# Layer-0 input norm: sum of squares moved to split fp32r matmuls, its hooks re-timed in the first projection, and weight-split lookahead adjusted

A Trainium2 kernel in Tile, reviewed for correctness before it was run.

## The reference

~~~python
import math
import jax, jax.numpy as jnp
from jax import lax
import numpy as np
D_MODEL = 1024
BATCH = 1
SEQ = 256
DEPTH = 2
DEC_BATCH = 8
DEC_SEQ = 1
PAST_LEN = 256
PAGE_SIZE = 128
HEAD_DIM = 64
MIX_WIDTH = D_MODEL
A_HEADS = (MIX_WIDTH // 2) // HEAD_DIM
A_WIDTH = A_HEADS * HEAD_DIM
B_WIDTH = MIX_WIDTH - A_WIDTH
B_GROUPS = 4
B_GROUP_DIM = B_WIDTH // B_GROUPS
CHUNK = 128
MOBA_BLOCK = 256
MOBA_TOPK = 3
ROPE_THETA = 500000.0
ROPE_DIMS = HEAD_DIM // 4
C_HEADS = (MIX_WIDTH // 2) // HEAD_DIM
C_WIDTH = C_HEADS * HEAD_DIM
D_WIDTH = MIX_WIDTH - C_WIDTH
POOL_WINDOWS = (2, 4, 8, 16)
POOL_GROUPS = len(POOL_WINDOWS)
POOL_GROUP_DIM = D_WIDTH // POOL_GROUPS
POOL_STATE = max(POOL_WINDOWS) - 1
Q_BLOCK = 128
D_FF = ((8 * D_MODEL // 3 + 255) // 256) * 256
CONV_W = 3
EPS = 1e-6
kernel_name = "moba_gmlp_stickbreaking_pool_convffn_step"
def rmsnorm(x, g):
    xf = x.astype(jnp.float32)
    y = xf * lax.rsqrt(jnp.mean(xf * xf, axis=-1, keepdims=True) + EPS)
    return (y * g).astype(x.dtype)
def layer_norm(x, g):
    xf = x.astype(jnp.float32)
    mu = jnp.mean(xf, axis=-1, keepdims=True)
    xc = xf - mu
    y = xc * lax.rsqrt(jnp.mean(xc * xc, axis=-1, keepdims=True) + EPS)
    return (y * g).astype(x.dtype)
def rope_partial(x, pos):
    half = ROPE_DIMS // 2
    inv_freq = ROPE_THETA ** (-(jnp.arange(half, dtype=jnp.float32) * 2.0 / ROPE_DIMS))
    ang = pos.astype(jnp.float32)[:, None] * inv_freq[None, :]
    cos = jnp.cos(ang)[None, :, None, :]
    sin = jnp.sin(ang)[None, :, None, :]
    xf = x.astype(jnp.float32)
    x1, x2, rest = xf[..., :half], xf[..., half:ROPE_DIMS], xf[..., ROPE_DIMS:]
    out = jnp.concatenate([x1 * cos - x2 * sin, x2 * cos + x1 * sin, rest], axis=-1)
    return out.astype(x.dtype)
def gather_pages(cache, page_table):
    g = cache[page_table]
    db, npg, pg = g.shape[0], g.shape[1], g.shape[2]
    return g.reshape(db, npg * pg, *g.shape[3:])
def moba_attention(q, k, v, q_pos):
    B, Tq, H, dh = q.shape
    L = k.shape[1]
    nb = -(-L // MOBA_BLOCK)
    pad = nb * MOBA_BLOCK - L
    kb = jnp.pad(k, ((0, 0), (0, pad), (0, 0), (0, 0))).reshape(B, nb, MOBA_BLOCK, H, dh)
    vb = jnp.pad(v, ((0, 0), (0, pad), (0, 0), (0, 0))).reshape(B, nb, MOBA_BLOCK, H, dh)
    kmean = jnp.mean(kb.astype(jnp.float32), axis=2)
    topk = min(MOBA_TOPK, nb)
    qb = Q_BLOCK if Tq % Q_BLOCK == 0 else Tq
    nqb = Tq // qb
    qs = q.reshape(B, nqb, qb, H, dh).transpose(0, 1, 3, 2, 4).reshape(B * nqb, H, qb, dh)
    ps = q_pos.reshape(nqb, qb)
    bidx = jnp.repeat(jnp.arange(B, dtype=jnp.int32), nqb)
    jidx = jnp.tile(jnp.arange(nqb, dtype=jnp.int32), B)
    scale = HEAD_DIM ** -0.5
    blk_off = jnp.arange(MOBA_BLOCK, dtype=jnp.int32)
    def one(args):
        qh, bi, ji = args
        pos = ps[ji]
        kbh = kb[bi].transpose(2, 0, 1, 3)
        vbh = vb[bi].transpose(2, 0, 1, 3)
        own = pos // MOBA_BLOCK
        gate = jnp.einsum('hqd,nhd->hqn', qh.astype(jnp.float32), kmean[bi])
        past = jnp.arange(nb)[None, None, :] < own[None, :, None]
        gate = jnp.where(past, gate, -jnp.inf)
        _, top = lax.top_k(gate, topk)
        top_ok = jnp.arange(topk)[None, None, :] < own[None, :, None]
        sel = jnp.concatenate([top, jnp.broadcast_to(own[None, :, None], (H, qb, 1))], axis=-1)
        ok = jnp.concatenate([jnp.broadcast_to(top_ok, (H, qb, topk)), jnp.ones((H, qb, 1), bool)], axis=-1)
        ks = jax.vmap(lambda kh, ih: kh[ih])(kbh, sel)
        vs = jax.vmap(lambda vh, ih: vh[ih])(vbh, sel)
        kpos = sel[..., None] * MOBA_BLOCK + blk_off
        mask = ok[..., None] & (kpos <= pos[None, :, None, None])
        s = jnp.einsum('hqd,hqjsd->hqjs', qh, ks).astype(jnp.float32) * scale
        s = jnp.where(mask, s, -jnp.inf)
        p = jax.nn.softmax(s.reshape(H, qb, -1), axis=-1).reshape(s.shape)
        return jnp.einsum('hqjs,hqjsd->qhd', p.astype(vs.dtype), vs)
    out = lax.map(one, (qs, bidx, jidx))
    return out.reshape(B, Tq, H, dh)
def stick_breaking_attention(q, k, v, q_pos):
    B, Tq, H, dh = q.shape
    L = k.shape[1]
    qb = Q_BLOCK if Tq % Q_BLOCK == 0 else Tq
    nqb = Tq // qb
    qs = q.reshape(B, nqb, qb, H, dh).transpose(1, 0, 2, 3, 4)
    ps = q_pos.reshape(nqb, qb)
    kpos = jnp.arange(L, dtype=jnp.int32)
    scale = HEAD_DIM ** -0.5
    def one(args):
        qh, pos = args
        z = jnp.einsum('bqhd,bkhd->bhqk', qh, k).astype(jnp.float32) * scale
        before = kpos[None, :] < pos[:, None]
        log_keep = jnp.where(before, jax.nn.log_sigmoid(-z), 0.0)
        later = lax.cumsum(log_keep, axis=3, reverse=True) - log_keep
        w = jnp.where(before, jnp.exp(jax.nn.log_sigmoid(z) + later), 0.0)
        return jnp.einsum('bhqk,bkhd->bqhd', w.astype(v.dtype), v)
    out = lax.map(one, (qs, ps))
    return out.transpose(1, 0, 2, 3, 4).reshape(B, Tq, H, dh)
def spatial_gating(u, v, sgu_w, sgu_b):
    B, T, _ = v.shape
    c = min(T, CHUNK)
    nc = T // c
    w = jnp.tril(sgu_w[:, :c, :c])
    vg = v.reshape(B, nc, c, B_GROUPS, B_GROUP_DIM)
    f = jnp.einsum('gts,bnsgd->bntgd', w, vg) + sgu_b[:, :c].T[None, None, :, :, None]
    return u * f.reshape(B, T, B_WIDTH)
def pool_mixer(u_prev, u_new, pos, pool_w, pool_scale):
    B, T, _ = u_new.shape
    P = u_prev.shape[1]
    u_all = jnp.concatenate([u_prev, u_new], axis=1).astype(jnp.float32)
    cs = jnp.pad(jnp.cumsum(u_all, axis=1), ((0, 0), (1, 0), (0, 0)))
    end = cs[:, P + 1:P + 1 + T]
    parts = []
    for g, w in enumerate(POOL_WINDOWS):
        sl = slice(g * POOL_GROUP_DIM, (g + 1) * POOL_GROUP_DIM)
        start = cs[:, P + 1 - w:P + 1 - w + T, sl]
        cnt = jnp.minimum(pos + 1, w).astype(jnp.float32)[None, :, None]
        parts.append((end[..., sl] - start) / cnt)
    pooled = jnp.concatenate(parts, axis=-1) - u_new.astype(jnp.float32)
    pooled = pooled.astype(u_new.dtype).reshape(B, T, POOL_GROUPS, POOL_GROUP_DIM)
    mixed = jnp.einsum('btgc,gcd->btgd', pooled, pool_w).reshape(B, T, D_WIDTH)
    return mixed * pool_scale
def moba_gmlp_mixer(x, pos, past_kv, norm_g, w_in, sgu_gain, sgu_w, sgu_b, w_out):
    B, T, _ = x.shape
    h = rmsnorm(x, norm_g)
    z = h @ w_in
    q, k, v, bu, bv = jnp.split(z, [A_WIDTH, 2 * A_WIDTH, 3 * A_WIDTH, 3 * A_WIDTH + B_WIDTH], axis=-1)
    q = rope_partial(q.reshape(B, T, A_HEADS, HEAD_DIM), pos)
    k = rope_partial(k.reshape(B, T, A_HEADS, HEAD_DIM), pos)
    v = v.reshape(B, T, A_HEADS, HEAD_DIM)
    new_kv = jnp.stack([k, v], axis=2)
    if past_kv is None:
        k_all, v_all = k, v
    else:
        k_all = jnp.concatenate([past_kv[:, :, 0], k], axis=1)
        v_all = jnp.concatenate([past_kv[:, :, 1], v], axis=1)
    a = moba_attention(q, k_all, v_all, pos).reshape(B, T, A_WIDTH)
    bvn = layer_norm(jax.nn.gelu(bv), sgu_gain)
    b_out = spatial_gating(jax.nn.gelu(bu), bvn, sgu_w, sgu_b)
    y = jnp.concatenate([a, b_out], axis=-1) @ w_out
    return x + y, new_kv, bvn
def sb_pool_mixer(x, pos, past_kv, pool_prev, norm_g, w_in, pool_w, pool_scale, w_out):
    B, T, _ = x.shape
    h = rmsnorm(x, norm_g)
    z = h @ w_in
    q, k, v, u = jnp.split(z, [C_WIDTH, 2 * C_WIDTH, 3 * C_WIDTH], axis=-1)
    q = q.reshape(B, T, C_HEADS, HEAD_DIM)
    k = k.reshape(B, T, C_HEADS, HEAD_DIM)
    v = v.reshape(B, T, C_HEADS, HEAD_DIM)
    new_kv = jnp.stack([k, v], axis=2)
    if past_kv is None:
        k_all, v_all = k, v
    else:
        k_all = jnp.concatenate([past_kv[:, :, 0], k], axis=1)
        v_all = jnp.concatenate([past_kv[:, :, 1], v], axis=1)
    c_out = stick_breaking_attention(q, k_all, v_all, pos).reshape(B, T, C_WIDTH)
    d_out = pool_mixer(pool_prev, u, pos, pool_w, pool_scale)
    new_pool = jnp.concatenate([pool_prev, u], axis=1)[:, -POOL_STATE:]
    y = jnp.concatenate([c_out, d_out], axis=-1) @ w_out
    return x + y, new_kv, new_pool
def conv_ffn(x, prev, norm_g, w_gate, w_up, conv_w, conv_b, w_down):
    T = x.shape[1]
    h = rmsnorm(x, norm_g)
    g = h @ w_gate
    g_all = jnp.concatenate([prev, g], axis=1)
    gc = sum(conv_w[i] * g_all[:, i:i + T] for i in range(CONV_W)) + conv_b
    a = jax.nn.gelu(gc) * (h @ w_up)
    return x + a @ w_down, g_all[:, -(CONV_W - 1):]
def setup_inputs(seed: int = 0) -> dict:
    key = jax.random.key(seed)
    ks = jax.random.split(key, 32)
    f32 = jnp.float32
    nrm = lambda k, shape, s: jax.random.normal(k, shape, f32) * s
    n_pages = PAST_LEN // PAGE_SIZE
    n_used = DEC_BATCH * n_pages
    n_phys = n_used + n_used // 4
    perm = jax.random.permutation(ks[0], n_phys)
    page_table = perm[:n_used].reshape(DEC_BATCH, n_pages).astype(jnp.int32)
    in0 = 3 * A_WIDTH + 2 * B_WIDTH
    in1 = 3 * C_WIDTH + D_WIDTH
    return {
        "x_prompt": nrm(ks[1], (BATCH, SEQ, D_MODEL), 1.0),
        "x_sample": nrm(ks[2], (DEC_BATCH, DEC_SEQ, D_MODEL), 1.0),
        "cache_l0_kv": nrm(ks[3], (n_phys, PAGE_SIZE, 2, A_HEADS, HEAD_DIM), 1.0),
        "cache_l1_kv": nrm(ks[4], (n_phys, PAGE_SIZE, 2, C_HEADS, HEAD_DIM), 1.0),
        "page_table": page_table,
        "state_l1_pool": nrm(ks[5], (DEC_BATCH, POOL_STATE, D_WIDTH), 1.0),
        "state_ffn_conv": nrm(ks[6], (DEPTH, DEC_BATCH, CONV_W - 1, D_FF), 1.0),
        "l0_norm": 1.0 + nrm(ks[7], (D_MODEL,), 0.02),
        "l0_w_in": nrm(ks[8], (D_MODEL, in0), D_MODEL ** -0.5),
        "l0_sgu_gain": 1.0 + nrm(ks[9], (B_WIDTH,), 0.02),
        "l0_sgu_w": nrm(ks[10], (B_GROUPS, CHUNK, CHUNK), CHUNK ** -0.5),
        "l0_sgu_b": 1.0 + nrm(ks[11], (B_GROUPS, CHUNK), 0.1),
        "l0_w_out": nrm(ks[12], (MIX_WIDTH, D_MODEL), MIX_WIDTH ** -0.5),
        "l1_norm": 1.0 + nrm(ks[13], (D_MODEL,), 0.02),
        "l1_w_in": nrm(ks[14], (D_MODEL, in1), D_MODEL ** -0.5),
        "l1_pool_w": nrm(ks[15], (POOL_GROUPS, POOL_GROUP_DIM, POOL_GROUP_DIM), POOL_GROUP_DIM ** -0.5),
        "l1_pool_scale": 1.0 + nrm(ks[16], (D_WIDTH,), 0.1),
        "l1_w_out": nrm(ks[17], (MIX_WIDTH, D_MODEL), MIX_WIDTH ** -0.5),
        "ffn_norm": 1.0 + nrm(ks[18], (DEPTH, D_MODEL), 0.02),
        "ffn_w_gate": nrm(ks[19], (DEPTH, D_MODEL, D_FF), D_MODEL ** -0.5),
        "ffn_w_up": nrm(ks[20], (DEPTH, D_MODEL, D_FF), D_MODEL ** -0.5),
        "ffn_conv_w": nrm(ks[21], (DEPTH, CONV_W, D_FF), CONV_W ** -0.5),
        "ffn_conv_b": nrm(ks[22], (DEPTH, D_FF), 0.02),
        "ffn_w_down": nrm(ks[23], (DEPTH, D_FF, D_MODEL), D_FF ** -0.5),
        "final_norm": 1.0 + nrm(ks[24], (D_MODEL,), 0.02),
    }
def reference(x_prompt, x_sample, cache_l0_kv, cache_l1_kv, page_table, state_l1_pool, state_ffn_conv,
              l0_norm, l0_w_in, l0_sgu_gain, l0_sgu_w, l0_sgu_b, l0_w_out,
              l1_norm, l1_w_in, l1_pool_w, l1_pool_scale, l1_w_out,
              ffn_norm, ffn_w_gate, ffn_w_up, ffn_conv_w, ffn_conv_b, ffn_w_down, final_norm):
    pos_p = jnp.arange(SEQ, dtype=jnp.int32)
    pos_s = PAST_LEN + jnp.arange(DEC_SEQ, dtype=jnp.int32)
    past0 = gather_pages(cache_l0_kv, page_table)
    past1 = gather_pages(cache_l1_kv, page_table)
    bp = x_prompt.shape[0]
    pool_zero = jnp.zeros((bp, POOL_STATE, D_WIDTH), x_prompt.dtype)
    conv_zero = jnp.zeros((bp, CONV_W - 1, D_FF), x_prompt.dtype)
    xp, xs = x_prompt, x_sample
    conv_p, conv_s = [], []
    for layer in range(DEPTH):
        if layer % 2 == 0:
            xp, kv0_p, _ = moba_gmlp_mixer(xp, pos_p, None, l0_norm, l0_w_in, l0_sgu_gain, l0_sgu_w, l0_sgu_b, l0_w_out)
            xs, kv0_s, sgu_v_s = moba_gmlp_mixer(xs, pos_s, past0, l0_norm, l0_w_in, l0_sgu_gain, l0_sgu_w, l0_sgu_b, l0_w_out)
        else:
            xp, kv1_p, pool_p = sb_pool_mixer(xp, pos_p, None, pool_zero, l1_norm, l1_w_in, l1_pool_w, l1_pool_scale, l1_w_out)
            xs, kv1_s, pool_s = sb_pool_mixer(xs, pos_s, past1, state_l1_pool, l1_norm, l1_w_in, l1_pool_w, l1_pool_scale, l1_w_out)
        xp, cp = conv_ffn(xp, conv_zero, ffn_norm[layer], ffn_w_gate[layer], ffn_w_up[layer], ffn_conv_w[layer], ffn_conv_b[layer], ffn_w_down[layer])
        xs, cs = conv_ffn(xs, state_ffn_conv[layer], ffn_norm[layer], ffn_w_gate[layer], ffn_w_up[layer], ffn_conv_w[layer], ffn_conv_b[layer], ffn_w_down[layer])
        conv_p.append(cp)
        conv_s.append(cs)
    y_prompt = rmsnorm(xp, final_norm)
    y_sample = rmsnorm(xs, final_norm)
    ffn_conv_p = jnp.stack(conv_p, axis=0)
    ffn_conv_s = jnp.stack(conv_s, axis=0)
    return (y_prompt, y_sample, kv0_p, kv0_s, sgu_v_s, kv1_p, kv1_s, pool_p, pool_s, ffn_conv_p, ffn_conv_s)
_drawn_inputs = setup_inputs
def setup_inputs(seed=0):
    import zlib
    import numpy as np
    out = dict(_drawn_inputs(seed))
    spreads = {}
    factors = {'l0_sgu_gain': 2.974, 'l1_norm': 2.681, 'ffn_conv_b': 4.341, 'final_norm': 2.851}
    for name, (base, spread) in spreads.items():
        noise = np.random.default_rng([zlib.crc32(name.encode()), seed]).standard_normal(out[name].shape)
        drawn = base * np.exp(spread * noise) if base else spread * noise
        out[name] = __import__('jax').numpy.asarray(drawn.astype(out[name].dtype))
    for name, factor in factors.items():
        out[name] = (out[name] * factor).astype(out[name].dtype)
    return out
~~~

## The kernel before

This version passed the check below.

Parts that the change does not touch are left out, as marked.

~~~python
from contextlib import ExitStack
import numpy as np
import concourse.bass as bass
import concourse.tile as tile
from concourse import mybir
from concourse._compat import with_exitstack
F32 = mybir.dt.float32
F32R = mybir.dt.float32r
BF16 = mybir.dt.bfloat16
I32 = mybir.dt.int32
AF = mybir.ActivationFunctionType
ALU = mybir.AluOpType
AX = mybir.AxisListType
PSUM = bass.MemoryType.PSUM
P = 128
D = 1024
KD = D // P
SEQ = 256
NS = 8
T = SEQ + NS
TP = 272
WP = 144
X0 = 7
W0 = 2
HD = 64
NH = 8
PAST = 256
PAGE = 128
NPG = PAST // PAGE
NPHYS = 20
DFF = 2816
NF = DFF // P
EPS = 1e-6
MMB = 4
KQ, MQ = 5, 6
WARM = 15
NEG = -1e30
SCALE = HD ** -0.5
POOLW = (2, 4, 8, 16)
NST = 15
# ... lines 41 to 67 left out
_PHASES = _phases()
_NB = sum(len(o) for _, o in _PHASES)
C8 = 6
_CHUNKS = [8] * C8 + [16] * ((_NB - 8 * C8) // 16)
assert sum(_CHUNKS) == _NB
_COLS = {"in0": {"q": 0, "k": 4, "v": 8, "bu": 12, "bv": 16}, "in1": {"q": 0, "k": 4, "v": 8, "u": 12}}
# ... lines 74 to 102 left out
_FIRST = [((0, 2), (0, 1)), ((2, 6), (1, 1)), ((6, 8), (1, 2)), ((8, 12), (2, 2)), ((12, 16), (2, 3)), ((16, 20), (3, 4)), ((20, 24), (4, 5)), ((0, 0), (5, 8))]
# ... lines 104 to 114 left out
_VEC = {}
# ... lines 116 to 122 left out
_NVEC = _vec_layout()
_CST = {}
def _consts():
# ... lines 126 to 137 left out
    C, S = np.ones((P, T), f), np.zeros((P, T), f)
# ... lines 139 to 143 left out
    _EDGE = np.zeros((P, 384), f)
    _EDGE[r[1:], r[1:]], _EDGE[r, 2 * P + r] = 1, 1
    _ROPE = np.ascontiguousarray(np.concatenate([C, S], 1))
# ... lines 147 to 153 left out
    add("icnt", np.concatenate([np.tile((f(1) / np.minimum(np.arange(16) + 1, w).astype(f))[None, :], (P, 1)) for w in POOLW], 1))
    return np.ascontiguousarray(np.concatenate(parts, 1))
_CST_ARR = _consts()
_INS = [
# ... lines 158 to 162 left out
_OUTS = [
# ... lines 164 to 168 left out
def tile_decoder_step(ctx: ExitStack, tc: tile.TileContext, a):
    nc = tc.nc
    v, s, g = nc.vector, nc.scalar, nc.gpsimd
    fixed = [False]
    class TensorE:
        @staticmethod
        def keep(i):
            return tc.keep_in_program_order(i) if fixed[0] else i
        def matmul(self, *x, **k):
            return self.keep(nc.tensor.matmul(*x, **k))
        def transpose(self, *x, **k):
            return self.keep(nc.tensor.transpose(*x, **k))
    pe = TensorE()
    con = ctx.enter_context(tc.tile_pool(name="con", bufs=1))
    rawp = ctx.enter_context(tc.tile_pool(name="rawp", bufs=3))
    gap0 = ctx.enter_context(tc.tile_pool(name="gap0", bufs=1))
    wsh = ctx.enter_context(tc.tile_pool(name="wsh", bufs=4))
    gap1 = ctx.enter_context(tc.tile_pool(name="gap1", bufs=1))
    wsl = ctx.enter_context(tc.tile_pool(name="wsl", bufs=4))
    gap2 = ctx.enter_context(tc.tile_pool(name="gap2", bufs=1))
    up = ctx.enter_context(tc.tile_pool(name="up", bufs=24))
    pp = ctx.enter_context(tc.tile_pool(name="pp", bufs=5))
    sm = ctx.enter_context(tc.tile_pool(name="sm", bufs=3))
    drp = ctx.enter_context(tc.tile_pool(name="drp", bufs=1, space=bass.MemoryType.DRAM))
    psm = ctx.enter_context(tc.tile_pool(name="psm", bufs=MMB, space=PSUM))
    psa = ctx.enter_context(tc.tile_pool(name="psa", bufs=8 - MMB, space=PSUM))
    def f4(name, shape=(P, 4, T), dt=F32):
        return up.tile(list(shape), dt, tag="u", name=name)
# ... lines 197 to 200 left out
    def at(name):
        return psa.tile([P, 512], F32, tag="at", name=name)
    X = con.tile([P, KD, T], F32, name="X")
    VEC = con.tile([P, _NVEC], F32, name="VEC")
    CST = con.tile([P, _CST_ARR.shape[1]], F32, name="CST")
    PT = con.tile([1, NS * NPG], I32, name="PT")
    CSTATE = con.tile([P, 2, 2, NF, NS], F32, name="CSTATE")
    C0 = con.tile([P, 2, NF, NS], F32, name="C0")
    PALL = con.tile([P, 4, NS, 16], F32, name="PALL")
    def mmb(name):
        return psm.tile([P, 512], F32, tag="mm", name=name)
# ... lines 212 to 217 left out
    chunk_of, off = {}, 0
    coff = []
    for ci, c in enumerate(_CHUNKS):
        coff.append(off)
        for t in range(off // 8, (off + c) // 8):
            chunk_of[t] = ci
        off += c
    NT = _NB // 8
    raws, splits = {}, {}
    def late(dst, src):
        tc.keep_in_program_order(nc.sync.dma_start(dst, src))
    gap0.tile([P, 32], F32, name="gap0")
    gap1.tile([P, 48], F32, name="gap1")
    gap2.tile([P, 40], F32, name="gap2")
    def wtiles(tt):
        return [p.tile([P, 8, WP], F32R, tag=f"w{x}", name=f"w{x}{tt}")[:, :, W0:W0 + P] for p, x in ((wsh, "h"), (wsl, "l"))]
    def by_block(w):
        return w.rearrange("p (b c) -> p b c", c=P)
    def raw(ci):
        if ci not in raws:
            n = _CHUNKS[ci] * P
            r = f4(f"raw{ci}", (P, n)) if ci < C8 else rawp.tile([P, n], F32, tag="raw", name=f"raw{ci}")
            o = (coff[ci] - NB1) * P * P
            raws[ci] = r
            late(r, a["w"][o:o + P * n].rearrange("(p f) -> p f", p=P))
        return raws[ci]
    LOOK = {19: 1, 21: 2, 105: 2, 106: 2, 107: 2, 108: 1, 109: 1, 110: 0, 111: 2}
    NEAR = (3, 5, 10, 12, 15, 16, 17, 18)
    turned = {}
    pos = [0]
    R0 = []
    def split(t):
        if t == 2:
            raw(7)
        for tt in range(len(splits), min(t + (2 if t in NEAR else LOOK.get(t, 3)), NT - 1) + 1):
            ci = chunk_of[tt]
            for c in range(ci, min(ci + 3, len(_CHUNKS))):
                raw(c)
            o = (tt * 8 - coff[ci]) * P
            src = by_block(raws[ci][:, o:o + 8 * P])
            h, l = splits[tt] = wtiles(tt)
            i = s.activation(h, src, AF.Copy)
            turned["wh", tt] = i
            if R0 and tt < 9:
                behind(i, last[0])
            if tt == 17:
                behind(i, turned["a", 3])
            if tt == 18:
                behind(i, turned["mu"])
            if tt == 19:
                behind(i, turned["sgu"])
            if tt == 21:
                behind(i, turned["high", 1])
            if tt == 24:
                behind(i, turned["osam"])
            if tt == 20:
                behind(i, turned["ob"])
            i = v.tensor_tensor(l, src, h.bitcast(F32), ALU.subtract)
            if tt == 6:
                behind(i, summed)
            if tt == 13:
                behind(i, turned["k", 1])
            if tt == 18:
                behind(i, turned["bv"])
            if tt == 21:
                behind(i, turned["bu", 3])
            if tt == 110:
                behind(i, turned["v", 2])
            if tt == 112:
                behind(i, turned["v", 3])
            if tt == 111:
                behind(i, turned["w", 3])
                behind(i, turned["v", 3])
            if tt == 108:
                behind(i, turned["z", 3])
                behind(i, turned["k", 3])
            if tt in (15, 16):
                behind(i, turned["p", 2 * tt - 29])
        return splits[t]
    spare = (4, 5, 48)
    def run(order, rhs, evac, hooks=None, ahead=None):
# ... lines 299 to 303 left out
        for m, k in order:
# ... lines 305 to 308 left out
            if m not in ps:
                ps[m] = at(f"mm{i}") if i in spare else psm.tile([P, 512], F32, tag="mm", name=f"mm{i}")
                first = True
                if ahead and m[1] == KD - 2:
                    e = m[0], KD - 1
                    ps[e] = psm.tile([P, 512], F32, tag="mm", name=f"mm{i}_ahead")
                    ahead(ps[e][:, :T])
            else:
                first = False
            left[m] -= 1
            o = ps[m][:, :T]
            xh, xl = rhs(m, k)
            end = left[m] == 0
            held = bool(ahead) and m[1] == KD - 1
            three = [lambda f, o=o, w=w[:, c, :], x=x, e=e, s=held: pe.matmul(o, w, x, start=f, stop=e, skip_group_check=s)
                     for w, x, e in (((h, xh, False), (h, xl, False), (l, xh, end)) if i < 48 else ((l, xh, False), (h, xl, False), (h, xh, end)))]
            if i < MQ * KQ:
                some.append((three, first))
                if i + 1 in (2, 6, 8, 12, 16, 20, 24, 28, 30):
                    for j in range(3):
                        for f, b in some:
                            tc.keep_in_program_order(f[j](b and j == 0))
                    some.clear()
            else:
                for j, f in enumerate(three):
                    f(first and j == 0)
            if left[m] == 0:
                evac(m, o)
            n += 1
            while hooks and n >= round(8 * (hooks[0][0] + 1)):
                for f in hooks.pop(0)[1]:
                    f()
# ... lines 341 to 345 left out
    CS = f4("ropecs", (P, 2, T))
    tc.keep_in_program_order(s.preload_act_table_set("natural_log_exp_and_others"))
    first, o = [], 0
    for i in range(len(_FIRST)):
        g_, w_, x_ = _first_cols(i)
        n = g_ + w_ + x_
        r = f4(f"xw{i}", (P, n))
        tc.keep_in_program_order(nc.sync.dma_start(r, a["xw"][o:o + P * n].rearrange("(p f) -> p f", p=P)))
        o += P * n
        first.append((r[:, :g_], r[:, g_:g_ + w_], r[:, g_ + w_:].rearrange("p (m t) -> p m t", t=T) if x_ else None))
    tc.keep_in_program_order(s.dma_start(PT, a["pt"]))
    for c in (3, 4):
        raw(c)
# ... lines 359 to 365 left out
    GAIN = first[0][0]
    xin = [x[:, i, :] for _, _, x in first if x is not None for i in range(x.shape[1])]
    pw = at("warm")
    unit = [nc.const_aps.tensor(1.0, (P, n), BF16) for n in (1, 256)]
    def busy():
        tc.keep_in_program_order(pe.matmul(pw[:1, :256], unit[0], unit[1], start=True, stop=True))
    for i in range(WARM):
        busy()
    ident = cst("ident")
    ones = con.tile([P, P], F32, name="ones")
    g.memset(ones, 1.0)
    onesr = con.tile([P, P], F32R, name="onesr")
    epst = con.tile([P, 1], F32, name="epst")
    g.memset(epst, EPS)
    def operand_tile(dst, m, src, gain, pin=False):
        h, l = dst[0][:, m % 4, :], dst[1][:, m % 4, :]
        i = s.activation(h, src, AF.Copy, scale=gain)
        j = v.scalar_tensor_tensor(l, src, gain, h.bitcast(F32), ALU.mult, ALU.subtract)
        if pin:
            tc.keep_in_program_order(i)
            tc.keep_in_program_order(j)
    class Norm:
        def __init__(self, name):
            self.name, self.acc = name, None
        def add(self, m):
            q = sm.tile([P, T], F32, tag="sq", name=f"sq_{self.name}{m}")
            s.activation(q, X[:, m, :], AF.Square)
            if self.acc is None:
                self.acc = q
            elif m == 1:
                n = sm.tile([P, T], F32, tag="acc", name=f"acc_{self.name}", bufs=2)
                g.tensor_tensor(n, self.acc, q, ALU.add)
                self.acc = n
            else:
                g.tensor_tensor(self.acc, self.acc, q, ALU.add)
        def split(self):
            self.hl = [sm.tile([P, T], F32R, tag=f"n{x}", name=f"n{x}_{self.name}", bufs=1) for x in "hl"]
            halves(*self.hl, self.acc)
        def finish(self):
            return rstd_of(self.hl, 1.0 / D, self.name, w=onesr)
    def rstd_of(parts, scale, name, pin=False, bank=None, w=None):
        p = (bank or at)(f"ns_{name}")
        for i, x in enumerate(parts):
            mm = pe.matmul(p[:, :T], ones if w is None else w, x, start=i == 0, stop=i == len(parts) - 1)
            if pin:
                tc.keep_in_program_order(mm)
        R = sm.tile([P, T], F32, tag="R", name=f"R_{name}", bufs=2)
        s.activation(R, p[:, :T], AF.Ln, bias=epst, scale=scale)
        last[0] = turned[name] = s.activation(R, R, AF.Exp, scale=-0.5)
        return R
    last = [None]
    def behind(i, j):
        tc.add_manual_dep(i.ins, j.ins.name, mybir.DependencyInfo(mybir.DependencyClass.NoSync, mybir.DependencyReason.DATA), reason="order")
    def halves(h, l, src):
        s.activation(h, src, AF.Copy)
        return v.tensor_tensor(l, src, h.bitcast(F32), ALU.subtract)
    def page_list(cache, name):
        tiles, todo = [], []
        def load(i):
            if i % NPG == 0:
                tiles.append(f4(f"{name}_{i}", (P, NPG, 512)))
            late(tiles[i // NPG][:, i % NPG, :], cache[bass.ds(regs[i], 1), :, :].rearrange("o p f -> (o p) f"))
        return tiles, [lambda i=i: load(i) for i in range(NS * NPG)]
    def drip_of(todo, n):
        def f():
            for _ in range(min(n, len(todo))):
                todo.pop(0)()
        return f
    def sample_z(name):
        qz = f4(f"qz_{name}", (P, 4, NS, 32))
        g.memset(qz, 0.0)
        return qz
    def sample_q(qz, q4, copy):
        flat = qz.rearrange("p t s c -> p t (s c)")
# ... lines 440 to 443 left out
    def sample_score(ps, qz, kt, seqs):
        for sq in seqs:
            for t in range(4):
                pe.matmul(ps[32 * t:32 * t + 32, :PAST].rearrange("p (g k) -> p g k", g=NPG), qz[:, t, sq, :],
                          kt[sq][:, :, t * P:(t + 1) * P], start=sq == 0, stop=sq == NS - 1, skip_group_check=True)
    def to_pz(src, fn):
        for pg in range(NPG):
# ... lines 451 to 453 left out
    def sample_av(st, pz, vtiles, gr, name):
        if gr == 0:
            st["pv"] = at(f"pv_{name}")
        pv = st["pv"]
        for pg in range(NPG):
            for j in range(4):
                sq = 4 * gr + j
                pe.matmul(pv[32 * j:32 * j + 32, :], pz[:, pg, sq, :], vtiles[sq][:, pg, :],
                          start=gr == 0 and pg == 0, stop=gr == 1 and pg == NPG - 1, skip_group_check=True)
        if gr == 1:
            s.activation(st["msk"], pv, AF.Copy)
    def sample_av_of(st, pz, vtiles, gr, name):
        return lambda: sample_av(st, pz, vtiles, gr, name)
    def sample_out(msk, name):
        po = at(f"po_{name}")
        for t in range(4):
            pe.transpose(po[:, 126 * t:126 * t + P], msk[:, t * P:(t + 1) * P], ident)
        return [(64 * c, 4 * gr, po[64 * c:64 * c + 64, 8 * gr + c::32].rearrange("p (t s) -> p t s", s=4)) for gr in range(2) for c in range(2)]
    PZ = con.tile([P, NPG, NS, 32], F32, name="PZ")
    g.memset(PZ, 0.0)
    qz0 = sample_z("l0")
    def v_pair(vt, src, t, name, bank=None):
        p = (bank or at)(f"vtp_{name}{t}")
        for kb in range(2):
            pe.transpose(p[:, kb * P:(kb + 1) * P], src[:, kb * P:(kb + 1) * P], ident)
        turned[name, t] = s.activation(vt[:, :, t * P:(t + 1) * P], p[:, :2 * P].rearrange("p (b d) -> p b d", b=2), AF.Copy)
    def av(pav, vt, w0, w1, h):
        o = pav[64 * (h % 2):64 * (h % 2) + 64, :SEQ]
        o0 = o if len(w0.shape) == 2 else o.rearrange("p (c i b) -> p c i b", c=2, i=4)
        pe.matmul(o0, vt(0, h), w0, start=True, stop=False)
        pe.matmul(o[:, P:], vt(1, h), w1, start=False, stop=True)
    def flat(z):
        return z.rearrange({4: "p j x y -> p (j x y)", 5: "p j x y z -> p (j x y z)"}[len(z.shape)])
    class Turn:
# ... lines 488 to 494 left out
        def write(self):
            self.far = drp.tile([P, 1024], F32, tag=self.name, name=f"{self.name}_far")
# ... lines 497 to 512 left out
    class Hooks(dict):
        def at(self, n, f, *args):
            self.setdefault(n, []).append(lambda: f(*args))
    def conv_prep(l):
        cw = vec("cw")
        w = lambda i: cw[:, (l * 3 + i) * NF:(l * 3 + i + 1) * NF].unsqueeze(2).to_broadcast([P, NF, NS])
        t = sm.tile([P, NF, NS], F32, tag="cprep", name=f"cprep{l}", bufs=1)
# ... lines 520 to 522 left out
    def ffn(l, xg, nrm, down_evac, hooks=None, ahead=None):
        cw, cb = vec("cw"), vec("cb")
        wc = lambda i, j: cw[:, (l * 3 + i) * NF + j:(l * 3 + i) * NF + j + 1]
        cvo = sm.tile([P, NF, 10], F32, tag="cvo", name=f"cvo{l}", bufs=1)
# ... lines 527 to 529 left out
        R = None
        nrm.split()
        def norm():
            nonlocal R
            R = nrm.finish()
            gelu_set()
        def evac(m, o):
            n, j = m
            if n == "g":
                wk = f4(f"wk{l}_{j}", (P, 2, T))
                C = wk[:, 0, :]
                G = wk[:, 1, :]
# ... lines 542 to 549 left out
            else:
                wk = half.pop(j)
                C, A = wk[:, 0, :], wk[:, 1, :]
# ... lines 553 to 579 left out
    def final():
# ... lines 581 to 584 left out
        sq = sm.tile([P, T], F32, tag="R", name="sq_last", bufs=2)
        L = KD - 1
# ... lines 587 to 601 left out
        def rest():
            acc = nrm.acc
            p = [mmb(f"ns_fin{b}") for b in range(2)]
            Y = [f4(f"y{i}", (P, w)) for i, w in enumerate((D, D + KD * NS))]
# ... lines 606 to 615 left out
            R = [sm.tile([P, w], F32, tag=f"Rf{b}", name=f"R_fin{b}", bufs=1) for b, w in enumerate((1, 1, NS))]
            def root(b):
                keep(s.activation(R[b], (p[0][:, :1], p[1][:, :1], p[1][:, 1:1 + NS])[b], AF.Sqrt, bias=epst, scale=1.0 / D))
            def inv(b):
                keep(v.reciprocal(R[b], R[b]))
            def scale(b, m):
                y, w = Y[b][:, m * P:], 2 * P
                keep(v.tensor_scalar(y[:, :w], yt[b, m][:, :w], R[b], None, ALU.mult))
# ... lines 624 to 635 left out
            inv(0)
            scale(0, 0)
            store(0, 0, D // 2)
            root(1)
            scale(0, 4)
            store(0, D // 2, D)
            inv(1)
            turn(1, 0, 1)
            turn(1, 2, 3)
            spread(acc, start=True, stop=False)
            spread(sq, start=False, stop=True)
            turn(1, 4, 5)
            turn(1, 6, 7)
            scale(1, 0)
            store(1, 0, D // 2)
            root(2)
            inv(2)
            keep(g.tensor_tensor(Y[1][:, D:].rearrange("p (m s) -> p m s", s=NS), X[:, :, SEQ:T], R[2].unsqueeze(1).to_broadcast([P, KD, NS]), ALU.mult))
            scale(1, 4)
            store(1, D // 2, D + KD * NS)
        return evac, rest, ahead
# ... lines 657 to 660 left out
    xg = [mv(f"xg_0{i}") for i in range(2)]
    for tt in range(C1):
        splits[tt] = wtiles(tt)
    def part(i, eng):
        (b, e), _ = _FIRST[i]
        h, l = [w[:, b % 8:b % 8 + e - b, :] for w in splits[b // 8]]
        src = by_block(first[i][1])
        tc.keep_in_program_order(s.activation(h, src, AF.Copy) if eng is s else v.tensor_copy(h, src))
        return lambda: tc.keep_in_program_order(v.tensor_tensor(l, src, h.bitcast(F32), ALU.subtract))
    keep = tc.keep_in_program_order
    def whole(tt, pieces=1):
        h, l = splits[tt] = wtiles(tt)
        ci = chunk_of[tt]
        o = (tt * 8 - coff[ci]) * P
        src = by_block(raws[ci][:, o:o + 8 * P])
        n = 8 // pieces
        for c in range(0, 8, n):
            keep(s.activation(h[:, c:c + n], src[:, c:c + n], AF.Copy))
            keep(v.tensor_tensor(l[:, c:c + n], src[:, c:c + n], h[:, c:c + n].bitcast(F32), ALU.subtract))
    def tile_by_v(m):
# ... lines 681 to 686 left out
    part(1, s)()
    sq0 = [f4(f"sq0_{i}") for i in range(2)]
    def tile(m):
        operand_tile(xg[m // 4], m, xin[m], GAIN[:, m:m + 1], pin=True)
    def square(m):
        keep(s.activation(sq0[m // 4][:, m % 4, :], xin[m], AF.Square))
    tile(1)
    part(2, s)()
    part(3, s)()
    tile(2)
    part(4, s)()
    square(0)
    tile(3)
    part(5, s)()
    square(1)
    tile(4)
    part(6, s)()
    square(2)
    for m in range(5, KD):
        tile(m)
    whole(3, 2)
    square(3)
    def sum0(q):
        keep(v.tensor_tensor(q[:, 0:2, :], q[:, 0:2, :], q[:, 2:4, :], ALU.add))
        keep(v.tensor_tensor(q[:, 0, :], q[:, 0, :], q[:, 1, :], ALU.add))
    whole(4)
    square(4)
    keep(s.activation(sq0[1][:, 1:4, :], first[-1][2], AF.Square))
    sum0(sq0[0])
    whole(5)
    sum0(sq0[1])
    summed = keep(v.tensor_tensor(sq0[1][:, 0, :], sq0[0][:, 0, :], sq0[1][:, 0, :], ALU.add))
    rope = f4("rope")
    held = []
    def norm0():
        R = rstd_of([sq0[1][:, 0, :]], 1.0 / D, "n0", True)
        R0.append(R)
        for m, o in held:
            in0_evac(m, o)
        v.tensor_tensor(rope[:, 0, :], CS[:, 0, :], R, ALU.mult)
        v.scalar_tensor_tensor(rope[:, 2, :], CS[:, 1, :], SCALE, R, ALU.mult, ALU.mult)
        g.tensor_tensor(rope[:, 1, :], CS[:, 1, :], R, ALU.mult)
    mask0 = con.tile([P, 384], F32, name="mask0")
    g.memset(mask0, 0.0)
    def masks():
        tc.keep_in_program_order(s.activation(onesr, ones, AF.Copy))
        for b in (0, SEQ):
            tc.keep_in_program_order(s.activation(mask0[:, b + 1:b + P], cst("low")[:, :P - 1], AF.Copy, scale=NEG))
    q4, k4, v4 = f4("q4"), f4("k4"), f4("v4")
    bv4, bu4 = f4("bv4"), f4("bu4")
    shuf = [(i ^ 8) if i < 16 else i for i in range(32)]
    def in0_evac(m, o):
        n, t = m
        if not R0:
            held.append((m, o))
            return
        if n in "qk":
            d = (q4 if n == "q" else k4)[:, t, :]
            z = pp.tile([P, T], F32, tag="p", name=f"rz_{n}{t}")
            v.stream_shuffle(z, o, shuf)
            if n == "q":
                v.scalar_tensor_tensor(d, o, SCALE, rope[:, 0, :], ALU.mult, ALU.mult)
            else:
                v.tensor_tensor(d, o, rope[:, 0, :], ALU.mult)
            v.tensor_tensor(z, z, rope[:, 2 if n == "q" else 1, :], ALU.mult)
            turned[m] = v.tensor_tensor(d, d, z, ALU.add)
        else:
            i = v.tensor_tensor({"v": v4, "bv": bv4, "bu": bu4}[n][:, t, :], o, R0[0], ALU.mult)
            turned[m] = i
    ktiles, kload = page_list(a["kt0"], "K0")
    vtiles, vload = page_list(a["vp0"], "V0")
    st0 = {}
    catA, catB = [], []
    def heads(t):
        return [(q4[b:b + 64, t, :], k4[b:b + 64, t, :]) for b in (0, 64)]
    def s_qk(t):
        pss, hd = [at(f"S0_{2 * t + i}") for i in range(2)], heads(t)
        for ps, (qh, kh) in zip(pss, hd):
            tc.keep_in_program_order(pe.matmul(ps[:, 0:P], qh[:, 0:P], kh[:, 0:P], start=True, stop=False, skip_group_check=True))
        for ps, (qh, kh) in zip(pss, hd):
            tc.keep_in_program_order(pe.matmul(ps[:, P:384], qh[:, P:SEQ], kh[:, 0:SEQ], start=False, stop=True, skip_group_check=True))
        for i, ps in enumerate(pss):
            s_soft(2 * t + i, ps)
    def s_soft(h, ps):
        st = sm.tile([P, 4], F32, tag="st", name=f"st0_{h}")
        pr = pp.tile([P, 384], F32, tag="p", name=f"p0_{h}")
        for i, (c0, c1) in enumerate(((0, P), (P, 384))):
            v.tensor_tensor_reduce(pr[:, c0:c1], ps[:, c0:c1], mask0[:, c0:c1], -1.0, 3e38, ALU.add, ALU.min, st[:, i:i + 1])
        for i, (c0, c1) in enumerate(((0, P), (P, 384))):
            s.activation(pr[:, c0:c1], pr[:, c0:c1], AF.Exp, bias=st[:, i:i + 1], scale=-1.0, accum_out=st[:, 2 + i:3 + i])
        v.reciprocal(st[:, 2:4], st[:, 2:4])
        turned["p", h] = v.tensor_scalar(pr[:, 0:P], pr[:, 0:P], st[:, 2:3], None, ALU.mult)
        turned["a", h] = s.activation(pr[:, P:384], pr[:, P:384], AF.Copy, scale=st[:, 3:4])
        st0["p", h] = pr
    def s_squares(h):
        if h % 4 == 0:
            turn0.append(Turn("turn0" + "ab"[h // 4]))
        turned["p", h] = turn0[h // 4].squares(h % 4, st0["p", h])
        if h > 3:
            behind(turned["p", h], turned["bvn"])
    def s_own(n):
        pt = (mmb, at)[n](f"pt0_own{n}")
        for i in range(4):
            pe.transpose(pt[:, i * P:(i + 1) * P], st0.pop(("p", 4 * n + i))[:, SEQ:384], ident)
        if n == 0:
            st0["own"] = f4("pT0_own", (P, 8, P))
        turned["t", 3 + n] = s.activation(st0["own"][:, 4 * n:4 * n + 4, :], pt.rearrange("p (i q) -> p i q", q=P), AF.Copy)
    def v_squares(ts):
        if not turnv:
            turnv.append(Turn("turnv", (4, 32, 8)))
        for t in ts:
            turned["vsq", t] = turnv[0].squares(t, v4[:, t, :], turnv[0].src[:, :, :, t::4].rearrange("p j b c -> p c j b"))
            behind(turned["vsq", t], turned["p", 7] if t > 1 else turned["v", 3])
    def v_of(c, h):
        return turnv[0].dst.rearrange("p i b x -> p (i b) x")[:, HD * (h % 2):HD * (h % 2) + HD, 4 * c + h // 2]
    turn0, turnv = [], []
    def s_av(t):
        if t == 0:
            catA.extend(mv("catA0"))
        pav = at(f"pav0_{t}")
        for h in (2 * t, 2 * t + 1):
            av(pav, v_of, turn0[h // 4].of(h % 4), st0["own"][:, h, :], h)
        turned["cat", t] = s.activation(catA[0][:, t, :SEQ], pav[:, :SEQ], AF.Copy)
        v.tensor_tensor(catA[1][:, t, :SEQ], pav[:, :SEQ], catA[0][:, t, :SEQ].bitcast(F32), ALU.subtract)
    L1 = PAST + 1
    def sm_soft():
        own = sm.tile([P, 4, 32], F32, tag="own", name="own", bufs=1)
# ... lines 814 to 820 left out
        st = sm.tile([P, 2], F32, tag="sts", name="sts", bufs=1)
        turned["most"] = v.tensor_reduce(st[:, 0:1], pS[:, :L1], AX.X, ALU.max, negate=True)
        behind(turned["most"], turned["bsq"])
        pr = pp.tile([P, L1], F32, tag="p", name="psamp")
# ... lines 825 to 827 left out
        ow = sm.tile([P, 4 * NS], F32, tag="ow", name="ow", bufs=1)
        v.tensor_scalar(ow, cst("sm"), pr[:, PAST:L1], None, ALU.mult)
        st0["ps"], st0["ow"] = pr, ow
    def sm_tr():
# ... lines 832 to 838 left out
        ob = sm.tile([P, 4, NS], F32, tag="ob", name="ob", bufs=1)
# ... lines 840 to 842 left out
    def sm_out():
        osam = sm.tile([P, 4, NS], F32, tag="osam", name="osam", bufs=1)
# ... lines 845 to 853 left out
    def sum4(e, t4, name):
        acc = sm.tile([P, T], F32, tag="acc", name=name, bufs=2)
        tc.keep_in_program_order(e.tensor_tensor(acc, t4[:, 0, :], t4[:, 1, :], ALU.add))
        e.tensor_tensor(acc, acc, t4[:, 2, :], ALU.add)
        turned[name] = e.tensor_tensor(acc, acc, t4[:, 3, :], ALU.add)
        return acc
    SUM1, SUM2 = g, v
    def parts(x, name):
        h, l = [sm.tile([P, T], F32R, tag=f"n{e}", name=f"n{e}_{name}", bufs=1) for e in "hl"]
        s.activation(h, x, AF.Copy)
        g.tensor_tensor(l, x, h.bitcast(F32), ALU.subtract)
        return [h, l]
    def gm_first():
        i = s.preload_act_table_set("gelu_apprx_tanh_and_others")
        tc.keep_in_program_order(i)
        behind(i, last[0])
        tc.keep_in_program_order(s.activation(bv4, bv4, AF.Gelu_apprx_tanh))
        lnexp()
    def gm_mean():
        st0["acc"] = parts(sum4(SUM1, bv4, "bsum"), "bsum")
    def gm_var():
        pmu = mmb("pmu")
        for i, x in enumerate(st0["acc"]):
            pe.matmul(pmu[:, :T], onesr, x, start=i == 0, stop=i == 1)
        mu = sm.tile([P, T], F32, tag="sq", name="mu")
        turned["mu"] = s.activation(mu, pmu[:, :T], AF.Copy, scale=1.0 / 512)
        turned["bv"] = v.tensor_tensor(bv4, bv4, mu.unsqueeze(1).to_broadcast([P, 4, T]), ALU.subtract)
    def gm_square():
        sq4 = f4("sq4")
        behind(s.activation(sq4, bv4, AF.Square), turned["t", 3])
        st0["acc"] = parts(sum4(SUM2, sq4, "bsq"), "bsq")
    def gm_norm():
        Rb = rstd_of(st0["acc"], 1.0 / 512, "sgu", bank=mmb, w=onesr)
        for t in range(4):
            turned["bvn"] = v.scalar_tensor_tensor(bv4[:, t, :], bv4[:, t, :], vec("sg")[:, t:t + 1], Rb, ALU.mult, ALU.mult)
        bvn = sm.tile([P, 4, NS], F32, tag="bvn", name="bvn", bufs=1)
        tc.keep_in_program_order(g.tensor_copy(bvn, bv4[:, :, SEQ:T]))
        st0["bvn"] = bvn
        tc.keep_in_program_order(g.tensor_tensor(sguc[:, 0], sguc[:, 0], cst("low").unsqueeze(1).to_broadcast([P, 4, P]), ALU.mult))
    def gm_tr(t):
        if t == 0:
            st0["vgt"] = f4("vgt", (P, 2, 512))
            catB.extend(mv("catB0"))
        v_pair(st0["vgt"], bv4[:, t, :], t, "sgu")
    def gm_own():
        wide = lambda n: vec(n).unsqueeze(2).to_broadcast([P, 4, NS])
# ... lines 900 to 902 left out
    def gm_gate(t):
        pf = at(f"pf{t}")
        for c in range(2):
            pe.matmul(pf[:, c * P:(c + 1) * P], st0["vgt"][:, c, t * P:(t + 1) * P], sguc[:, 0, t, :], start=True, stop=True)
        turned["pf", t] = v.tensor_tensor(bv4[:, t, :SEQ].rearrange("p (c t) -> p c t", c=2), pf[:, :SEQ].rearrange("p (c t) -> p c t", c=2),
                        sguc[:, 1, t, :].unsqueeze(1).to_broadcast([P, 2, P]), ALU.add)
        if t > 1:
            behind(turned["pf", t], turned["gate", 1])
    def gm_mul(t):
        v.tensor_tensor(bu4[:, t, :], bu4[:, t, :], bv4[:, t, :], ALU.mult)
        turned["high", t] = s.activation(catB[0][:, t, :], bu4[:, t, :], AF.Copy)
        turned["gate", t] = v.tensor_tensor(catB[1][:, t, :], bu4[:, t, :], catB[0][:, t, :].bitcast(F32), ALU.subtract)
    def gm_gelu():
        i = s.preload_act_table_set("gelu_apprx_tanh_and_others")
        tc.keep_in_program_order(i)
        behind(i, last[0])
    def gm_bu(t):
        turned["gelu", t] = s.activation(bu4[:, t, :], bu4[:, t, :], AF.Gelu_apprx_tanh)
        if t == 2:
            behind(turned["gelu", t], turned["sgu", 3])
    hk = Hooks()
    fixed[0] = True
    blk = lambda b, f, *x: hk.at(b / 8 - 1, f, *x)
    def sm_q():
        st0["qz"] = sample_q(qz0, q4, lambda o, i: s.activation(o, i, AF.Copy))
    def sm_score():
        st0["sc"] = mmb("sc0")
        sample_score(st0["sc"], st0["qz"], ktiles, range(NS))
    def late_x(m):
        late(X[:, m:m + 2, :], a["x"].rearrange("p (m t) -> p m t", t=T)[:, m:m + 2, :])
    for n in range(8):
        blk((26, 42, 50, 58, 66, 70, 74, 78)[n], drip_of(kload, 2))
        blk((96, 99, 112, 118, 124, 130, 136, 142)[n], drip_of(vload, 2))
    blk(125, lambda: turn0[0].write())
    for f in (lambda: turn0[1].write(), lambda: turnv[0].write(), lambda: turn0[0].read()):
        blk(143, f)
    blk(143, lambda: turn0[1].read())
    blk(143, lambda: turnv[0].read())
    blk(43, norm0)
    blk(44, masks)
    blk(49, gm_first)
    blk(64, late, VEC, a["vec"])
    blk(72, sm_q)
    for t in range(4):
        blk((98, 124)[t // 2], s_qk, t)
    for h, b in enumerate((114, 114, 121, 121)):
        blk(b, s_squares, h)
    blk(123, s_own, 0)
    blk(123, gm_square)
    for h in range(4, 8):
        blk(136, s_squares, h)
    blk(133, v_squares, (0, 1))
    blk(136, v_squares, (2, 3))
    blk(140, s_own, 1)
    blk(96, sgu_load)
    blk(62, gm_mean)
    blk(120, gm_var)
    blk(124, sm_score)
    blk(124, sm_soft)
    blk(135, gm_norm)
    blk(137, gm_gelu)
    blk(143, sm_tr)
    blk(156, lambda: late(a["bvn"], st0["bvn"]))
    for t in range(4):
        blk((150, 150, 151, 152)[t], gm_tr, t)
    blk(152, gm_own)
    for t in range(4):
# ... lines 970 to 982 left out
    for i in range(2):
        blk(8, sample_av_of(st0, PZ, vtiles, i, "l0"))
    for t in range(4):
        blk(8, s_av, t)
# ... lines 987 to 998 left out
    for n in range(8):
        hk.at(n, drip_of(kload, 2))
    ffn(0, xg, norm_f, evac, hk)
    late(PALL, a["pstate"].rearrange("p (g s i) -> p g s i", g=4, s=NS))
# ... lines 1003 to 1010 left out
    plp = sm.tile([P, 4, NST], F32, tag="plp", name="plp", bufs=1)
# ... lines 1012 to 1014 left out
    R = None
    def norm1():
        nonlocal R
        R = nrm1.finish()
# ... lines 1019 to 1021 left out
    keeps = [con.tile([P, 385], F32, name=f"keep{i}") for i in range(2)]
# ... lines 1023 to 1032 left out
    def stick_all(w, z):
        n = PAST
        keep = sm.tile([P, T], F32, tag="sq", name="keep_s")[:, :n]
# ... lines 1036 to 1040 left out
    def z_qk(t):
# ... lines 1042 to 1047 left out
        for i, ps in enumerate(pss):
            w = st1["w", 2 * t + i] = pp.tile([P, 384], F32, tag="p", name=f"w1_{2 * t + i}")
# ... lines 1050 to 1075 left out
    def zs_score():
        ps = mmb("sc1")
        sample_score(ps, sample_q(qz1, q4, lambda o, i: s.activation(o, i, AF.Copy)), ktiles, range(NS))
        w = st1["zs"] = pp.tile([P, PAST], F32, tag="p", name="zs")
# ... lines 1080 to 1086 left out
    def zs_out():
        osam = sm.tile([P, 4, NS], F32, tag="osam", name="osam1", bufs=1)
# ... lines 1089 to 1091 left out
    PW = 16
    U, A, B = [f4(f"pool{x}", (P, 4, PW + SEQ)) for x in "uab"]
# ... lines 1094 to 1099 left out
    def pool_sum():
        g.tensor_copy(plp, U[:, :, PW + SEQ - NST:])
        src = U
        for t, W in enumerate(POOLW):
# ... lines 1104 to 1107 left out
            ss = sm.tile([P, NS], F32, tag="ss", name=f"ss{t}", bufs=2)
            v.tensor_reduce(ss, PALL[:, t, :, 16 - W:16], AX.X, ALU.add)
            v.scalar_tensor_tensor(pl[:, t, SEQ:T], ss, 1.0 / W, PALL[:, t, :, NST], ALU.mult, ALU.subtract)
        for e, src in enumerate((A, B)):
            hd = sm.tile([P, 2, 16], F32, tag="hd", name=f"hd{e}", bufs=2)
# ... lines 1113 to 1119 left out
    def pool_mix(t):
# ... lines 1121 to 1124 left out
        full = st1["mix", t] = sm.tile([P, T], F32, tag="acc", name=f"pmix{t}", bufs=2)
# ... lines 1126 to 1187 left out
def _lay(inp):
# ... lines 1189 to 1192 left out
    vecs = {"n1": col(f["l1_norm"]), "f0": col(f["ffn_norm"][0]), "f1": col(f["ffn_norm"][1]),
            "fin": col(f["final_norm"]), "sg": col(f["l0_sgu_gain"]), "ps": col(f["l1_pool_scale"]),
            "cw": col(f["ffn_conv_w"].reshape(-1)), "cb": col(f["ffn_conv_b"].reshape(-1)),
            "w00": np.tile(f["l0_sgu_w"][:, 0, 0][None, :], (P, 1)), "b00": np.tile(f["l0_sgu_b"][:, 0][None, :], (P, 1))}
    ws = _pack_weights(f["l0_w_in"], f["l0_w_out"], f["l1_w_in"], f["l1_w_out"], f["ffn_w_gate"], f["ffn_w_up"], f["ffn_w_down"])
    xt = x.T.reshape(KD, P, T).transpose(1, 0, 2)
    return {
# ... lines 1200 to 1211 left out
        "sgu": np.concatenate([f["l0_sgu_w"].transpose(2, 0, 1).reshape(P, 512), np.tile(f["l0_sgu_b"].reshape(1, 512), (P, 1))], 1),
        "poolw": f["l1_pool_w"].transpose(1, 0, 2).reshape(P, 512),
    }
def kernel(**inputs):
# ... lines 1216 to 1220 left out
    for n, arr in lay.items():
        arr = np.ascontiguousarray(arr)
        arrays["in_" + n] = arr
        aps[n] = nc.dram_tensor("in_" + n, arr.shape, mybir.dt.from_np(arr.dtype), kind="ExternalInput").ap()
    for n, shape in _OUTS:
        aps[n] = nc.dram_tensor("out_" + n, shape, F32, kind="ExternalOutput").ap()
# ... lines 1227 to 1249 left out
~~~

## The change

The layer-0 RMS statistic was reduced over partitions by one slow fp32 matmul. The new code splits the summed squares into a high and a low fp32r half and accumulates two cheap matmuls against `onesr` in one PSUM bank. Preparing the halves, the high matmul and the low matmul with the Ln/Exp become three hooks at blocks 40, 44 and 46, so that TensorE does not wait on ScalarE and GpSimd. Weight tile 8 is split one step earlier, which makes its ordering edge behind the norm unnecessary.

~~~diff
--- before.py
+++ after.py
@@ -241,9 +241,9 @@
             raws[ci] = r
             late(r, a["w"][o:o + P * n].rearrange("(p f) -> p f", p=P))
         return raws[ci]
     LOOK = {19: 1, 21: 2, 105: 2, 106: 2, 107: 2, 108: 1, 109: 1, 110: 0, 111: 2}
-    NEAR = (3, 5, 10, 12, 15, 16, 17, 18)
+    NEAR = (3, 10, 12, 15, 16, 17, 18)
     turned = {}
     pos = [0]
     R0 = []
     def split(t):
@@ -257,10 +257,8 @@
             src = by_block(raws[ci][:, o:o + 8 * P])
             h, l = splits[tt] = wtiles(tt)
             i = s.activation(h, src, AF.Copy)
             turned["wh", tt] = i
-            if R0 and tt < 9:
-                behind(i, last[0])
             if tt == 17:
                 behind(i, turned["a", 3])
             if tt == 18:
                 behind(i, turned["mu"])
@@ -408,8 +406,10 @@
         for i, x in enumerate(parts):
             mm = pe.matmul(p[:, :T], ones if w is None else w, x, start=i == 0, stop=i == len(parts) - 1)
             if pin:
                 tc.keep_in_program_order(mm)
+        return rstd(p, scale, name)
+    def rstd(p, scale, name):
         R = sm.tile([P, T], F32, tag="R", name=f"R_{name}", bufs=2)
         s.activation(R, p[:, :T], AF.Ln, bias=epst, scale=scale)
         last[0] = turned[name] = s.activation(R, R, AF.Exp, scale=-0.5)
         return R
@@ -717,10 +717,18 @@
     sum0(sq0[1])
     summed = keep(v.tensor_tensor(sq0[1][:, 0, :], sq0[0][:, 0, :], sq0[1][:, 0, :], ALU.add))
     rope = f4("rope")
     held = []
+    def norm0_parts():
+        tc.keep_in_program_order(s.activation(onesr, ones, AF.Copy))
+        st0["acc"] = parts(sq0[1][:, 0, :], "n0")
+    def norm0_high():
+        p = st0["ns"] = at("ns_n0")
+        pe.matmul(p[:, :T], onesr, st0["acc"][0], start=True, stop=False)
     def norm0():
-        R = rstd_of([sq0[1][:, 0, :]], 1.0 / D, "n0", True)
+        p = st0["ns"]
+        pe.matmul(p[:, :T], onesr, st0["acc"][1], start=False, stop=True)
+        R = rstd(p, 1.0 / D, "n0")
         R0.append(R)
         for m, o in held:
             in0_evac(m, o)
         v.tensor_tensor(rope[:, 0, :], CS[:, 0, :], R, ALU.mult)
@@ -728,9 +736,8 @@
         g.tensor_tensor(rope[:, 1, :], CS[:, 1, :], R, ALU.mult)
     mask0 = con.tile([P, 384], F32, name="mask0")
     g.memset(mask0, 0.0)
     def masks():
-        tc.keep_in_program_order(s.activation(onesr, ones, AF.Copy))
         for b in (0, SEQ):
             tc.keep_in_program_order(s.activation(mask0[:, b + 1:b + P], cst("low")[:, :P - 1], AF.Copy, scale=NEG))
     q4, k4, v4 = f4("q4"), f4("k4"), f4("v4")
     bv4, bu4 = f4("bv4"), f4("bu4")
@@ -937,10 +944,12 @@
     for f in (lambda: turn0[1].write(), lambda: turnv[0].write(), lambda: turn0[0].read()):
         blk(143, f)
     blk(143, lambda: turn0[1].read())
     blk(143, lambda: turnv[0].read())
-    blk(43, norm0)
-    blk(44, masks)
+    blk(40, norm0_parts)
+    blk(44, norm0_high)
+    blk(46, norm0)
+    blk(46, masks)
     blk(49, gm_first)
     blk(64, late, VEC, a["vec"])
     blk(72, sm_q)
     for t in range(4):
~~~

## The check

The check is the build for the chip, then a run in the instruction-level simulator with its race detector on. The run must end, and the outputs must be finite and agree with the reference within bounds. The ways it can end:

A. it passes
B. a data race: two accesses to the same memory (SBUF, PSUM or DRAM) that nothing orders, a PSUM bank conflict among them
C. a semaphore race: a wait that different increments can meet, or an increment or clear that is not ordered with a wait and can change what the wait sees
D. deadlock or hang: instructions wait on each other for ever, whether the build finds the cycle, the simulator stops, or the run times out
E. NaN or inf turns up in an output or on the way
F. wrong values: finite, but they differ from the reference by more than the check allows
G. a read of memory that was never written or still holds another tile's data, or an access out of bounds
H. the build refuses the kernel: no space, an operand or instruction that the hardware rules do not allow, or a check of the builder such as low-precision accumulation
I. the chip stops the program with an error

## The review, before the run

**Operands of the new reduction.** `norm0_parts` writes `onesr`, then `parts` makes `nh` and `nl` from `sq0[1][:, 0, :]`, which `summed` completed. `gm_mean` already uses the same helper with the same shape and dtypes. `nh`/`nl` have `bufs=1`; the next user is `gm_mean` at 62, after the low matmul at 46. Safe.

**`onesr`.** Its only write moves from 44 to 40, and its first reader is at 44. Safe.

**PSUM.** `ns_n0` takes an `at` bank, open from 44 to 46. Live `at` tiles are `mm4`, `mm5`, `ns_n0`, then `mm48`, which can use the bank of `warm`. That fits 4 slots. The matmuls in between go to other banks, so none of them clears anything that the low half needs. Safe.

**TensorE order.** `fixed[0] = True` precedes the run, so dropping `pin` loses nothing. High waits on ScalarE and low on GpSimd, and neither waits on later TensorE work. No cycle.

**Weight lookahead.** With 5 out of `NEAR`, `split(5)` at i=40 also splits tt=8. Its slot was tile 4's, last read by block 39. `raw(9)` is issued earlier and waits for the splits of tt=6 and 7, already emitted. The removed `behind` could no longer fire, because tt=8 now precedes `R0`. The later `turned[...]` lookups happen at the same t as before, so no KeyError.

**Activation tables.** The gelu preload at 49 still goes behind `last[0]`, the Exp. Safe.

**Numerics.** High plus low fp32r against exact ones is ample.

**The held evacuations: least trust.** `norm0` runs
`for m, o in held: in0_evac(m, o)`
before
`v.tensor_tensor(rope[:, 0, :], CS[:, 0, :], R, ALU.mult)`.
For a q or k output, `in0_evac` reads `rope[:, 0, :]` and `rope[:, 2 or 1, :]`. The code is right only if no q or k projection finishes before the norm hook. The hook moved from 43 to 46, so what finishes in between matters.

Six outputs are open first (`KQ, MQ = 5, 6`): blocks 0–29 cover k=0..4 for all six, and 18 blocks remain. The order code is not shown. ScalarE prepares x tiles 5, 6 and 7 together before `whole(3, 2)`, which suits an m-major tail where blocks 30, 31 and 32 need k=5, 6, 7. Completions are then n=33, 36, 39, 42, 45, 48. At 43 exactly four outputs were held. At 46 the fifth, done at n=45, is held too.

Which output is fifth? `gm_first` at 49 needs all four bv. `sm_q` at 72 copies from `q4`, apparently all four tiles, so bv, q and only one other output are done by nine. At least one of the first six is therefore a q, and the natural order is bv0–3, q0, q1. The old version passed with four held, so those four were not q or k. The fifth is then most likely q0.

In that case the q0 evacuation is traced while `rope` has no writer. No dependency can order it behind the writes that follow, and the tile has no data, or its bytes belong to an earlier `u` tile. This is a read of unwritten memory.

The escape is a k-major tail, with completions at 43..48. Only four outputs, presumably the bv tiles, would be held at 46, and the change would be sound.

**Chances.** A 35%, B 1%, C 1%, D 5%, E 4%, F 2%, G 49%, H 3%, I 0%.

Forecast: G

## The result

The version read memory that it had not written, or went out of bounds.

~~~text
RuntimeError: Attempt to read data for sbuf tensor rope_368 (id: 49) accessed memory that's uninitialized
~~~

## The repair

A later version passed the same check. Against the failing version:

~~~diff
--- before.py
+++ after.py
@@ -723,23 +723,25 @@
         st0["acc"] = parts(sq0[1][:, 0, :], "n0")
     def norm0_high():
         p = st0["ns"] = at("ns_n0")
         pe.matmul(p[:, :T], onesr, st0["acc"][0], start=True, stop=False)
     def norm0():
         p = st0["ns"]
         pe.matmul(p[:, :T], onesr, st0["acc"][1], start=False, stop=True)
         R = rstd(p, 1.0 / D, "n0")
         R0.append(R)
-        for m, o in held:
+        for m, o in held[:4]:
             in0_evac(m, o)
         v.tensor_tensor(rope[:, 0, :], CS[:, 0, :], R, ALU.mult)
         v.scalar_tensor_tensor(rope[:, 2, :], CS[:, 1, :], SCALE, R, ALU.mult, ALU.mult)
         g.tensor_tensor(rope[:, 1, :], CS[:, 1, :], R, ALU.mult)
+        for m, o in held[4:]:
+            in0_evac(m, o)
     mask0 = con.tile([P, 384], F32, name="mask0")
     g.memset(mask0, 0.0)
     def masks():
         for b in (0, SEQ):
             tc.keep_in_program_order(s.activation(mask0[:, b + 1:b + P], cst("low")[:, :P - 1], AF.Copy, scale=NEG))
     q4, k4, v4 = f4("q4"), f4("k4"), f4("v4")
     bv4, bu4 = f4("bv4"), f4("bu4")
     shuf = [(i ^ 8) if i < 16 else i for i in range(32)]
     def in0_evac(m, o):
~~~

## Which parts matter

Each of these was run through the same check:

- only the part of the repair at lines 732 to 732 (from `for m, o in held:`) of the failing version: read memory that it had not written, or went out of bounds ("RuntimeError: Attempt to read data for sbuf tensor q4_371 (id: 51) accessed memory that's partially uninitialized")
- only the part of the repair at lines 737 to 737 (from `mask0 = con.tile([P, 384], F32, name="mask0")`) of the failing version: read memory that it had not written, or went out of bounds, as before

## Why

**The fault.** `norm0` evacuates the held outputs before it writes `rope`:

`for m, o in held:` / `in0_evac(m, o)`

and only then

`v.tensor_tensor(rope[:, 0, :], CS[:, 0, :], R, ALU.mult)`, followed by the writes of `rope[:, 2, :]` and `rope[:, 1, :]`.

For an output named q or k, `in0_evac` reads `rope[:, 0, :]` and then `rope[:, 2 if n == "q" else 1, :]`. For v, bv or bu it reads `o` and `R0[0]`, and nothing of `rope`. The loop is therefore correct only while `held` contains no q or k output.

**What the re-timing did.** An output is held when it completes while `R0` is empty: `if not R0: held.append((m, o)); return`, in substance. `R0` is filled inside `norm0`. The change moved that hook from `blk(43, norm0)` to `blk(46, norm0)`. In `run`, `evac(m, o)` comes before `n += 1` and the hook loop, so an output that completes at block 44, 45 or 46 is now held. Before, it went straight through with `rope` already written.

One such output is a q tile. When the loop reaches it, its reads of `rope` are traced before any write of `rope`. No producer exists for them to wait for, and the writes traced afterwards are ordered behind those reads. The simulator stops with "Attempt to read data for sbuf tensor rope_368 (id: 49) accessed memory that's uninitialized".

**The repair.** The loop becomes `held[:4]` ahead of the `rope` writes, and a second loop over `held[4:]` follows them. The q evacuation then has real writers to depend on. This cures the order and does not merely quiet the check.

**What the partial runs show.** With `held[:4]` alone, the `rope` message goes away and `q4_371` is reported as "partially uninitialized". So `held` has more than four entries, and what was cut off includes a q evacuation that now never happens. With the second loop alone, the failure is as before, because the full loop still runs first. Both lines are needed: one removes the early read, the other performs the evacuation at a legal place.

The split at 4 works because no q or k output stands among the first four entries. Moving the whole loop below the three `rope` writes should serve as well (not run).

**Not involved.** The fp32r split, the two-matmul accumulation into `ns_n0`, the earlier `onesr` copy, the shorter `NEAR` and the removed `behind` all remain in the version that passes.

**Not settled.** The lines giving the tail order of the first projection are left out. The exact block at which the q output completes, its index, and the length of `held` beyond "more than four" are therefore not shown. The message does not say which of the two `rope` reads tripped first.

## On a chip

It would do harm on a chip, though no chip run is shown: the q evacuation would multiply by whatever bytes lay in `rope`'s place, and the layer-0 attention heads of that q tile would be wrong, with nothing in the code shown to report it. This rests on the code, where the readers precede the writers, and on the Trainium skill's TensorE page, which describes VectorE's queue as strict FIFO, so its reads of `rope` run before its own later writes.

## The review in hindsight

The review named the cause and the letter. The deciding step was to ask what a later hook leaves in `held`: "The hook moved from 43 to 46, so what finishes in between matters." It then used the earlier pass as evidence, "The old version passed with four held, so those four were not q or k", and the deadlines of `gm_first` and `sm_q` to place a q among the first six outputs.

The order of the blocks is left out above, so completions at 33, 36, 39, 42 and 45 were a guess. The review said that the order code is not shown and named the k-major alternative, though it also wrote "At 43 exactly four outputs were held" as if it were settled. The runs confirm that a q output was held and that more than four entries existed. They do not confirm block 45 or index 0.

## What to carry to other kernels

When a hook moves later in a pipeline, list what is deferred until that hook and recount it at the new time; a queue that held only simple cases may now hold one with further operands. Inside the function that drains such a queue, check that every tile a drained item can read is written above the drain loop. Tile orders a read behind writes already traced, so it cannot rescue a read that comes before the first write in the code.
